# Hybrid layer: retention and gated linear recurrence between normalised dense projections

A Trainium2 kernel in Tile, and a series of changes to it. Each change is traced through the code, then its result is given.

The kernel multiplies the transposed input by `w_in` in a seven-product blocked scheme, with each fp32 operand split into a high and a low part so that `mm3` issues three matmuls per block. `v_phase` computes the values, and `Runner` steps through `Quad` objects for the recurrence, its gates and the retention queries, keys and gates, while `fillers` interleaves their follow-up work between products. Intermediate results go to DRAM tiles such as `qk_d`, `g_d`, `l_d` and `o_d`. In the second half the right-hand pools are closed and reopened, `Retention` runs from `fillers`, and `unit_o` accumulates the output projection, first for `l_d` tiles and then for `o_d` tiles, before the closing normalisation. The scheduler orders engines and transfers from the traced reads and writes, and each tile waits for a slot of its tag.

## The inputs

The reference program's inputs, by name, type and shape:

~~~text
x: float32 [1, 1024, 1024]
norm_in_g: float32 [1024]
w_in: float32 [1024, 6144]
conv_w: float32 [4, 1024]
conv_b: float32 [1024]
gate_a_w: float32 [8, 128, 128]
gate_a_b: float32 [8, 128]
gate_x_w: float32 [8, 128, 128]
gate_x_b: float32 [8, 128]
lru_lambda: float32 [1024]
w_out: float32 [2048, 1024]
norm_out_g: float32 [1024]
~~~

## The kernel

This version passes the check below.

~~~python
import math
from contextlib import ExitStack
import numpy as np
import concourse.bass as bass
import concourse.tile as tile
from concourse import mybir
from concourse._compat import with_exitstack
F32 = mybir.dt.float32
F32R = mybir.dt.float32r
I32 = mybir.dt.int32
AF = mybir.ActivationFunctionType
ALU = mybir.AluOpType
P = 128
T = 1024
D = 1024
NT = T // P
NK = D // P
H = 8
HD = 128
EPS = 1e-6
CONV = 4
LRU_C = 8.0
C_Q, C_K, C_V, C_G, C_XL, C_GL = (i * 1024 for i in range(6))
RSQRT_MAGIC = 1597463007.0
PAR_GIN, PAR_CW, PAR_CB, PAR_BA, PAR_BX, PAR_LAM = 0, 8, 40, 48, 56, 64
PAR_N = 72
def decay_logs():
    h = np.arange(H, dtype=np.float32)
    return np.log1p(-np.exp2(-5.0 - h)).astype(np.float64)
@with_exitstack
def hybrid_layer(
    ctx: ExitStack,
    tc: tile.TileContext,
    x: bass.AP,
    xT: bass.AP,
    par: bass.AP,
    w_in: bass.AP,
    gate_w: bass.AP,
    w_out: bass.AP,
    g_out: bass.AP,
    cst: bass.AP,
    ident_in: bass.AP,
    mask_in: bass.AP,
    rot_t: bass.AP,
    rot_n: bass.AP,
    out: bass.AP,
):
    nc = tc.nc
    pe, act, dve, pool, sp = nc.tensor, nc.scalar, nc.vector, nc.gpsimd, nc.sync
    log_g = decay_logs()
    gamma_c = [float(np.float32(math.exp(P * log_g[h]))) for h in range(H)]
    HALF = D // 2
    TH = T // 2
    DRAM = bass.MemoryType.DRAM
    def pool_on(side, name, bufs):
        return tc.tile_pool(name=name, bufs=bufs, side=side, reuse_waits="tile")
    const = ctx.enter_context(tc.tile_pool(name="const", bufs=1, side="left"))
    small = ctx.enter_context(tc.tile_pool(name="small", bufs=4, side="left"))
    ps_p = ctx.enter_context(tc.tile_pool(name="ps_p", bufs=8, space=bass.MemoryType.PSUM))
    dram = ctx.enter_context(tc.tile_pool(name="dram", bufs=1, space=DRAM))
    def psum():
        return ps_p.tile([P, 512], F32, name="pp", tag="pp")
    def rsqrt(v, n):
        i = small.tile([P, n], I32, name="rs_i", tag=f"rs_i{n}")
        y = small.tile([P, n], F32, name="rs_y", tag=f"rs_y{n}")
        s = small.tile([P, n], F32, name="rs_s", tag=f"rs_s{n}")
        dve.tensor_scalar(out=i, in0=v.bitcast(I32), scalar1=1, scalar2=None,
                          op0=ALU.logical_shift_right)
        dve.tensor_scalar(out=y.bitcast(I32), in0=i, scalar1=-1.0, scalar2=RSQRT_MAGIC,
                          op0=ALU.mult, op1=ALU.add)
        for _ in range(3):
            dve.scalar_tensor_tensor(out=s, in0=y, scalar=-0.5, in1=v, op0=ALU.mult, op1=ALU.mult)
            dve.tensor_tensor(out=s, in0=s, in1=y, op=ALU.mult)
            dve.scalar_tensor_tensor(out=y, in0=s, scalar=1.5, in1=y, op0=ALU.add, op1=ALU.mult)
        return y
    def rsqrt_act(v, n):
        y = small.tile([P, n], F32, name="rs_y", tag=f"rs_y{n}")
        s = small.tile([P, n], F32, name="rs_s", tag=f"rs_s{n}")
        act.activation(out=s, in_=v, func=AF.Sqrt)
        dve.reciprocal(out=y, in_=s)
        dve.scalar_tensor_tensor(out=s, in0=y, scalar=-0.5, in1=v, op0=ALU.mult, op1=ALU.mult)
        dve.tensor_tensor(out=s, in0=s, in1=y, op=ALU.mult)
        dve.scalar_tensor_tensor(out=y, in0=s, scalar=1.5, in1=y, op0=ALU.add, op1=ALU.mult)
        return y
    def split(src, hi, lo):
        act.copy(out=hi, in_=src)
        dve.tensor_tensor(out=lo, in0=src, in1=hi.bitcast(F32), op=ALU.subtract)
    def mm3(ps, lhs, rhs, first, last):
        (lh, ll), (rh, rl) = lhs, rhs
        for j, (a, b) in enumerate(((lh, rh), (lh, rl), (ll, rh))):
            pe.matmul(ps, a, b, start=first and j == 0, stop=last and j == 2,
                      skip_group_check=True)
    NAMES = ("P1", "P2", "P6", "P5", "P7", "P4", "P3")
    class Parts:
        def __init__(self, pool, tag="w"):
            self.hi, self.lo = [[pool.tile([P, 2, 512], F32R, name=tag + n, tag=tag)
                                 for _ in range(2)] for n in "hl"]
        def put(self, i, src):
            split(src, self.hi[i], self.lo[i])
        def put_row(self, k, src):
            split(src, *self.row(k))
        def row(self, k):
            return self.hi[k // 2][:, k % 2], self.lo[k // 2][:, k % 2]
        def token(self, k, t):
            return tuple(a[:, t * P:(t + 1) * P] for a in self.row(k))
    par_sb = const.tile([P, PAR_N], F32, name="par_sb")
    sp.dma_start(out=par_sb, in_=par)
    ss = const.tile([P, NT], F32, name="ss")
    ms = const.tile([P, NT], F32, name="ms")
    rstd = const.tile([P, NT], F32, name="rstd")
    rstd_b = const.tile([P, T], F32, name="rstd_b")
    cst_sb = const.tile([P, 2 * H], F32, name="cst_sb")
    ident = const.tile([P, P], F32, name="ident")
    v_d = dram.tile([2, NT, P, 512], F32, name="v_d")
    qk_d = dram.tile([2, NT, P, 2, 4, P], F32, name="qk_d")
    g_d = dram.tile([2, NT, P, 4, P], F32, name="g_d")
    o_d = dram.tile([NT, P, 2, 4, P], F32, name="o_d")
    l_d = dram.tile([8, P, T], F32, name="l_d")
    s_stack = ExitStack()
    xs_pool = {n: s_stack.enter_context(pool_on("right", "s" + n, 4)) for n in NAMES}
    slabs = s_stack.enter_context(pool_on("right", "slabs", 9))
    raw = s_stack.enter_context(pool_on("right", "raw", 2))
    sums = s_stack.enter_context(pool_on("right", "sums", 2))
    xs, xr = {}, {}
    def load_x(name, pl, tag, kh, th, each=None):
        xr[name] = []
        for i in range(2):
            a = pl.tile([P, 2, 512], F32, name="x" + name, tag=tag)
            for j in range(2):
                k = kh * 4 + i * 2 + j
                sp.dma_start(out=a[:, j], in_=xT[k * P:(k + 1) * P, th * TH:(th + 1) * TH])
                gain = par_sb[:, PAR_GIN + k:PAR_GIN + k + 1]
                if each:
                    dve.tensor_scalar(out=a[:, j], in0=a[:, j], scalar1=gain, scalar2=None,
                                      op0=ALU.mult)
                    each(2 * i + j, a[:, j])
                else:
                    act.activation(out=a[:, j], in_=a[:, j], func=AF.Copy, scale=gain)
            xr[name].append(a)
    def combine(out, a, b, op):
        for o, x_, y_ in zip(out, a, b):
            dve.tensor_tensor(out=o, in0=x_, in1=y_, op=op)
    def x_parts(name, src):
        xs[name] = Parts(xs_pool[name])
        for i in range(2):
            xs[name].put(i, src[i])
    def token_rms(pl, tag):
        for t in range(NT):
            def f(t=t):
                xt = pl.tile([P, T], F32, name="xt", tag=tag)
                sp.dma_start(out=xt, in_=x[t * P:(t + 1) * P, :])
                act.activation(out=xt, in_=xt, func=AF.Square, accum_out=ss[:, t:t + 1])
            yield f
        def g():
            dve.tensor_scalar(out=ms, in0=ss, scalar1=1.0 / D, scalar2=EPS, op0=ALU.mult, op1=ALU.add)
            for js in (slice(0, 4), slice(4, 8)):
                dve.tensor_copy(out=rstd[:, js], in_=rsqrt(ms[:, js], 4))
        yield g
    def make_rstd_b():
        ones = sums.tile([P, P], F32, name="ones", tag="sum")
        dve.memset(ones, 1.0)
        for th in range(2):
            diag = raw.tile([P, 4, P], F32, name="diag", tag="raw")
            dve.tensor_tensor(out=diag, in0=ident.unsqueeze(1).to_broadcast([P, 4, P]),
                              in1=rstd[:, 4 * th:4 * th + 4].unsqueeze(2).to_broadcast([P, 4, P]),
                              op=ALU.mult)
            ps = psum()
            pe.matmul(ps, ones, diag.rearrange("p a b -> p (a b)"), start=True, stop=True)
            act.copy(out=rstd_b[:, th * 512:(th + 1) * 512], in_=ps)
    lam = par_sb[:, PAR_LAM:PAR_LAM + 8]
    c1 = const.tile([P, 8], F32, name="c1")
    c2 = const.tile([P, 8], F32, name="c2")
    def decay_exponent():
        sp_a = const.tile([P, 8], F32, name="sp_a")
        sp_b = const.tile([P, 8], F32, name="sp_b")
        sp_c = const.tile([P, 8], F32, name="sp_c")
        act.activation(out=sp_a, in_=lam, func=AF.Abs)
        act.activation(out=sp_a, in_=sp_a, func=AF.Exp, scale=-1.0)
        dve.tensor_scalar(out=sp_b, in0=sp_a, scalar1=2.0, scalar2=None, op0=ALU.add)
        dve.reciprocal(out=sp_b, in_=sp_b)
        dve.tensor_tensor(out=sp_a, in0=sp_a, in1=sp_b, op=ALU.mult)
        dve.tensor_tensor(out=sp_b, in0=sp_a, in1=sp_a, op=ALU.mult)
        dve.tensor_scalar(out=sp_c, in0=sp_b, scalar1=2.0 / 17.0, scalar2=None, op0=ALU.mult)
        for j in range(15, 1, -2):
            dve.scalar_tensor_tensor(out=sp_c, in0=sp_c, scalar=2.0 / j, in1=sp_b,
                                     op0=ALU.add, op1=ALU.mult)
        dve.scalar_tensor_tensor(out=sp_c, in0=sp_c, scalar=2.0, in1=sp_a, op0=ALU.add, op1=ALU.mult)
        dve.tensor_scalar(out=sp_b, in0=lam, scalar1=-1.0, scalar2=0.0, op0=ALU.mult, op1=ALU.max)
        dve.tensor_tensor(out=sp_b, in0=sp_b, in1=sp_c, op=ALU.add)
        dve.tensor_scalar(out=c1, in0=sp_b, scalar1=-LRU_C, scalar2=None, op0=ALU.mult)
        dve.tensor_scalar(out=c2, in0=sp_b, scalar1=-2.0 * LRU_C, scalar2=None, op0=ALU.mult)
    def v_phase():
        with pool_on("left", "vb", 6) as vb, pool_on("left", "vo", 10) as vo:
            bw, c, todo = {}, {}, []
            def half():
                return vo.tile([P, 512], F32, name="vo", tag="vo")
            def load(kh, ch, pl, tag, each=None):
                r = []
                for i in range(2):
                    a = pl.tile([P, 2, 512], F32, name="bt", tag=tag)
                    r0 = kh * HALF + i * 256
                    for j in range(2):
                        sp.dma_start(out=a[:, j], in_=w_in[r0 + j * P:r0 + (j + 1) * P,
                                                           C_V + ch * HALF:C_V + (ch + 1) * HALF])
                    r.append(a)
                return r
            def w_parts(name, src):
                bw[name] = Parts(slabs)
                for i in range(2):
                    bw[name].put(i, src[i])
            def product(name, ps, t, first, last, ks=range(4)):
                for k in ks:
                    mm3(ps, xs[name].token(k, t), bw[name].row(k), first and k == 0, last and k == 3)
            def fill():
                f = todo.pop(0) if todo else None
                if f:
                    f()
            def snap(n, t, ps):
                c[n, t] = half()
                act.copy(out=c[n, t], in_=ps)
            def put(n, t, ps, op, hf, th):
                a = c.pop((n, t))
                dve.tensor_tensor(out=a, in0=ps, in1=a, op=op)
                sp.dma_start(out=v_d[hf, 4 * th + t], in_=a)
            A = [psum() for _ in range(4)]
            xs["P1"], bw["P1"] = Parts(xs_pool["P1"]), Parts(slabs)
            xr["A11"] = [xs_pool["P3"].tile([P, 2, 512], F32, name="xA11", tag="w") for _ in range(2)]
            b11 = [vb.tile([P, 2, 512], F32, name="bt", tag="bt") for _ in range(2)]
            for k in range(4):
                xa, ba = xr["A11"][k // 2][:, k % 2], b11[k // 2][:, k % 2]
                sp.dma_start(out=xa, in_=xT[k * P:(k + 1) * P, :TH])
                sp.dma_start(out=ba, in_=w_in[k * P:(k + 1) * P, C_V:C_V + HALF])
                dve.tensor_scalar(out=xa, in0=xa, scalar1=par_sb[:, PAR_GIN + k:PAR_GIN + k + 1],
                                  scalar2=None, op0=ALU.mult)
                bw["P1"].put_row(k, ba)
                xs["P1"].put_row(k, xa)
            for k in range(4):
                for t in range(4):
                    product("P1", A[t], t, True, False, [k])
            b21 = load(1, 0, vb, "bt")
            load_x("A12", xs_pool["P4"], "w", 1, 0)
            w_parts("P2", b21)
            x_parts("P2", xr["A12"])
            for t in range(4):
                snap("c11", t, A[t])
            load_x("A21", xs_pool["P4"], "w", 0, 1)
            b12 = load(0, 1, vb, "bt")
            load_x("A22", sums, "sum", 1, 1)
            b22 = load(1, 1, raw, "raw")
            combine(b11, b11, b12, ALU.add)
            w_parts("P5", b11)
            s1 = [xs_pool["P3"].tile([P, 2, 512], F32, name="xS1", tag="w") for _ in range(2)]
            combine(s1, xr["A21"], xr["A22"], ALU.subtract)
            x_parts("P5", s1)
            for t in range(4):
                ps = psum()
                product("P2", ps, t, True, True)
                put("c11", t, ps, ALU.add, 0, 0)
                fill()
            E = [psum() for _ in range(4)]
            for t in range(4):
                product("P5", E[t], t, True, False)
                fill()
            combine(b11, b11, b22, ALU.add)
            w_parts("P6", b11)
            s3 = xr["A21"]
            combine(s3, xr["A11"], s3, ALU.subtract)
            s2 = xr["A11"]
            combine(s2, s1, s2, ALU.subtract)
            x_parts("P6", s2)
            sp.dma_start(out=cst_sb, in_=cst)
            sp.dma_start(out=ident, in_=ident_in)
            todo.extend(token_rms(vb, "bt"))
            for t in range(4):
                product("P6", A[t], t, False, False)
                snap("c12", t, A[t])
                fill()
            combine(b12, b12, b22, ALU.add)
            w_parts("P7", b12)
            x_parts("P7", s3)
            for t in range(4):
                product("P7", A[t], t, False, False)
                snap("c22", t, A[t])
                put("c22", t, E[t], ALU.subtract, 1, 1)
                fill()
            w_parts("P3", b22)
            s4 = xr["A12"]
            combine(s4, s2, s4, ALU.add)
            x_parts("P3", s4)
            b21 = load(1, 0, vb, "bt")
            combine(b11, b11, b21, ALU.add)
            w_parts("P4", b11)
            x_parts("P4", xr["A22"])
            todo.append(make_rstd_b)
            for t in range(4):
                product("P3", E[t], t, False, True)
                put("c12", t, E[t], ALU.subtract, 1, 0)
                fill()
            for t in range(4):
                product("P4", A[t], t, False, True)
                a = half()
                act.copy(out=a, in_=A[t])
                sp.dma_start(out=v_d[0, 4 + t], in_=a)
                fill()
            while todo:
                fill()
            decay_exponent()
    v_phase()
    class Quad:
        def __init__(self, col, pool_c, tag, post, halves=False):
            self.col, self.pool_c, self.tag, self.post = col, pool_c, tag, post
            self.order = "p (kh k) (h j c) -> p kh k j h c" if halves else \
                "p (kh k) (j h c) -> p kh k j h c"
        def load(self):
            r = raw.tile([P, 8, 256], F32, name="wraw", tag="raw")
            for kh in range(2):
                sp.dma_start(out=r[:, 4 * kh:4 * kh + 4],
                             in_=w_in[kh * HALF:(kh + 1) * HALF, self.col:self.col + 256]
                             .rearrange("(k p) c -> p k c", p=P))
            b = r.rearrange(self.order, kh=2, j=2, h=2)
            self.b = [[b[:, kh, :, j] for j in range(2)] for kh in range(2)]
            self.w = {}
        def pair(self):
            return [slabs.tile([P, 2, 4, 2, 64], F32R, name="wq", tag="w") for _ in range(2)]
        def put(self, name, h, l):
            h, l = [a.rearrange("p k h c -> p k (h c)") for a in (h, l)]
            self.w[name] = lambda k: (h[:, k], l[:, k])
        def prep1(self):
            (b11, b12), (b21, b22) = self.b
            s = slabs.tile([P, 2, 4, 2, 64], F32R, name="w11", tag="w")
            split(b11, s[:, 0], s[:, 1])
            self.put("P1", s[:, 0], s[:, 1])
            self.t24 = sums.tile([P, 2, 4, 2, 64], F32, name="t24", tag="sum")
            self.t13 = sums.tile([P, 2, 4, 2, 64], F32, name="t13", tag="sum")
            dve.tensor_tensor(out=self.t13[:, 0], in0=b11, in1=b12, op=ALU.add)
            dve.tensor_tensor(out=self.t24[:, 0], in0=self.t13[:, 0], in1=b22, op=ALU.add)
        def prep2(self):
            (b11, b12), (b21, b22) = self.b
            h, l = self.pair()
            for j, b in enumerate((b21, b22)):
                act.copy(out=h[:, j], in_=b)
            for j, (b, n) in enumerate(((b21, "P2"), (b22, "P3"))):
                dve.tensor_tensor(out=l[:, j], in0=b, in1=h[:, j].bitcast(F32), op=ALU.subtract)
                self.put(n, h[:, j], l[:, j])
            dve.tensor_tensor(out=self.t24[:, 1], in0=self.t24[:, 0], in1=b21, op=ALU.add)
        def prep3(self):
            (b11, b12), (b21, b22) = self.b
            h, l = self.pair()
            split(self.t24, h, l)
            self.put("P6", h[:, 0], l[:, 0])
            self.put("P4", h[:, 1], l[:, 1])
            dve.tensor_tensor(out=self.t13[:, 1], in0=b12, in1=b22, op=ALU.add)
        def prep4(self):
            h, l = self.pair()
            split(self.t13, h, l)
            self.put("P5", h[:, 0], l[:, 0])
            self.put("P7", h[:, 1], l[:, 1])
        def mm(self, name, ps, first, last):
            for k in range(4):
                mm3(ps, self.w[name](k), xs[name].row(k), first and k == 0, last and k == 3)
        def p1(self):
            self.cx, self.cy = [self.pool_c.tile([P, T], F32, name="c" + n, tag=self.tag)
                                for n in "xy"]
            self.A = psum()
            self.mm("P1", self.A, True, False)
            act.copy(out=self.cx[:, :TH], in_=self.A)
        def p2(self):
            ps = psum()
            self.mm("P2", ps, True, True)
            c = self.cx[:, :TH]
            dve.tensor_tensor(out=c, in0=ps, in1=c, op=ALU.add)
        def p6(self):
            self.mm("P6", self.A, False, False)
            act.copy(out=self.cy[:, :TH], in_=self.A)
        def p5(self):
            self.E = psum()
            self.mm("P5", self.E, True, False)
        def p7(self):
            self.mm("P7", self.A, False, False)
            c = self.cy[:, TH:]
            act.copy(out=c, in_=self.A)
            dve.tensor_tensor(out=c, in0=self.E, in1=c, op=ALU.subtract)
        def p4(self):
            self.mm("P4", self.A, False, True)
            act.copy(out=self.cx[:, TH:], in_=self.A)
        def p3(self):
            self.mm("P3", self.E, False, True)
            c = self.cy[:, :TH]
            dve.tensor_tensor(out=c, in0=self.E, in1=c, op=ALU.subtract)
    fillers = []
    def fill():
        if fillers:
            f = fillers.pop(0)
            if f:
                f()
    class Runner:
        def __init__(self, quads):
            self.q, self.i = quads, 0
            quads[0].load()
            for f in (quads[0].prep1, quads[0].prep2, quads[0].prep3, quads[0].prep4):
                f()
            quads[0].p1()
        def step(self):
            q = self.q[self.i]
            n = self.q[self.i + 1] if self.i + 1 < len(self.q) else None
            if n:
                n.load()
            q.p2()
            fill()
            q.p6()
            if n:
                n.prep1()
            fill()
            q.p5()
            fill()
            q.p7()
            if n:
                n.prep2()
            fill()
            if n:
                n.p1()
                n.prep3()
                fill()
            q.p4()
            fill()
            q.p3()
            if n:
                n.prep4()
            fill()
            q.post(q)
            self.i += 1
    def col(base, b):
        return par_sb[:, base + b:base + b + 1]
    ph_stack = ExitStack()
    gwp = ctx.enter_context(pool_on("left", "gwp", 1))
    w4 = ph_stack.enter_context(pool_on("left", "w4", 10))
    def big(dt=F32, name="big"):
        return w4.tile([P, T], dt, name=name, tag="w4")
    def post_gr(p):
        def gate(h, c):
            dve.tensor_tensor(out=c, in0=c, in1=rstd_b, op=ALU.mult)
            act.activation(out=c, in_=c, func=AF.Silu)
            sp.dma_start(out=g_d[h // 4, :, :, h % 4].rearrange("n p c -> p n c"),
                         in_=c.rearrange("p (n c) -> p n c", n=NT))
        def post(q):
            for i, c in enumerate((q.cx, q.cy)):
                fillers.append(lambda i=i, c=c: gate(2 * p + i, c))
        return post
    lru = {}
    def lru_conv(b, c):
        cw = [col(PAR_CW + 3 * b + j, b) for j in range(CONV)]
        def tap(d):
            dve.scalar_tensor_tensor(out=xc[:, d:], in0=c[:, :T - d], scalar=cw[3 - d],
                                     in1=xc[:, d:], op0=ALU.mult, op1=ALU.add)
        def first():
            nonlocal xc
            dve.tensor_tensor(out=c, in0=c, in1=rstd_b, op=ALU.mult)
            xc = big(name="xc")
            act.activation(out=xc, in_=c, func=AF.Identity, scale=cw[3], bias=col(PAR_CB, b))
            tap(1)
        def rest():
            tap(2)
            tap(3)
        def parts():
            xh, xl = big(F32R, "xh"), big(F32R, "xlo")
            split(xc, xh, xl)
            lru[b] = xc, xh, xl
        xc = None
        return [first, rest, parts]
    def lru_gates(gw, b):
        xc, xh, xl = lru[b]
        r, y = big(name="r"), big(name="y")
        o = (b % 2) * 256
        for dst, w, bias in ((r, o, PAR_BA), (y, o + P, PAR_BX)):
            for th in range(2):
                s = slice(th * 512, (th + 1) * 512)
                ps = psum()
                mm3(ps, tuple(gw[:, i, w:w + P] for i in range(2)), (xh[:, s], xl[:, s]), True, True)
                act.activation(out=dst[:, s], in_=ps, func=AF.Sigmoid, bias=col(bias, b))
        dve.tensor_tensor(out=y, in0=y, in1=xc, op=ALU.mult)
        lru[b] = r, y
    def lru_decay(bs):
        for b in bs:
            r, y = lru[b]
            a = big(name="a")
            act.activation(out=a, in_=r, func=AF.Exp, scale=c1[:, b:b + 1])
            act.activation(out=r, in_=r, func=AF.Exp, scale=c2[:, b:b + 1])
            act.activation(out=r, in_=r, func=AF.Relu, scale=-1.0, bias=1.0)
            lru[b] = r, y, a
    def lru_root(bs):
        for b in bs:
            act.activation(out=lru[b][0], in_=lru[b][0], func=AF.Sqrt)
    def lru_scan(b):
        r, y, a = lru[b]
        dve.tensor_tensor(out=y, in0=y, in1=r, op=ALU.mult)
        dve.tensor_tensor_scan(out=y, data0=a, data1=y, initial=0.0, op0=ALU.mult, op1=ALU.add)
    def lru_gated(b, g):
        y = lru.pop(b)[1]
        dve.tensor_tensor(out=y, in0=y, in1=g[b], op=ALU.mult)
        sp.dma_start(out=l_d[b], in_=y)
    def lru_quads():
        quads = []
        for p in range(4):
            bs = (2 * p, 2 * p + 1)
            g, gw = {}, []
            def gate_w_parts(p=p, gw=gw):
                gr = sums.tile([P, 2, 512], F32, name="graw", tag="sum")
                sp.dma_start(out=gr[:, 0], in_=gate_w[:, 512 * p:512 * p + 512])
                gw.append(gwp.tile([P, 2, 512], F32R, name="gw", tag="gw"))
                split(gr[:, 0], gw[0][:, 0], gw[0][:, 1])
            def post_x(q, bs=bs, gw=gw, gate_w_parts=gate_w_parts):
                x0, x1 = lru_conv(bs[0], q.cx), lru_conv(bs[1], q.cy)
                fillers.extend(x0 + [
                    gate_w_parts, x1[0], lambda: lru_gates(gw[0], bs[0]), *x1[1:], None, None,
                    lambda: lru_gates(gw[0], bs[1]), lambda: lru_decay(bs), lambda: lru_root(bs), lambda: lru_scan(bs[0]),
                    lambda: lru_scan(bs[1])])
            def post_g(q, bs=bs, g=g):
                def gate(b, c):
                    dve.tensor_tensor(out=c, in0=c, in1=rstd_b, op=ALU.mult)
                    act.activation(out=c, in_=c, func=AF.Silu)
                    g[b] = c
                for b, c in zip(bs, (q.cx, q.cy)):
                    fillers.extend([lambda b=b, c=c: gate(b, c), lambda b=b: lru_gated(b, g)])
            quads.append(Quad(C_XL + 256 * p, w4, "w4", post_x))
            quads.append(Quad(C_GL + 256 * p, w4, "w4", post_g))
            quads.append(Quad(C_G + 256 * p, w4, "w4", post_gr(p)))
        return quads
    rot = []
    def load_rot():
        for j in range(2):
            r = big(name="rot")
            sp.dma_start(out=r, in_=rot_t[:, j])
            dve.tensor_tensor(out=r, in0=r, in1=rstd_b, op=ALU.mult)
            rot.append(r)
    def post_qk(p, j):
        def turn(cx, cy):
            if not rot:
                load_rot()
            cos, sin = rot
            t = [big(name="t") for _ in range(2)]
            dve.tensor_tensor(out=t[0], in0=cy, in1=sin, op=ALU.mult)
            dve.tensor_tensor(out=t[1], in0=cx, in1=sin, op=ALU.mult)
            return t
        def post(q):
            t, cs = [], (q.cx, q.cy)
            def rest(d):
                c = cs[d]
                dve.tensor_tensor(out=c, in0=c, in1=rot[0], op=ALU.mult)
                dve.tensor_tensor(out=c, in0=c, in1=t[d], op=(ALU.subtract, ALU.add)[d])
                for i in range(2):
                    h = 2 * p + i
                    sp.dma_start(out=qk_d[h // 4, :, 64 * d:64 * d + 64, j, h % 4]
                                 .rearrange("n p c -> p n c"),
                                 in_=c[64 * i:64 * i + 64].rearrange("p (n c) -> p n c", n=NT))
            fillers.extend([lambda: t.extend(turn(*cs)), lambda: rest(0), lambda: rest(1)])
        return post
    def qk_quads():
        return [Quad((C_Q, C_K)[j] + 256 * p, w4, "w4", post_qk(p, j), halves=True)
                for p in range(4) for j in range(2)]
    lq = lru_quads()
    run = Runner(lq + qk_quads())
    while run.i < len(run.q):
        run.step()
    s_stack.close()
    op = {n: ctx.enter_context(pool_on("right", n, k)) for n, k in (
        ("qkc", 4), ("wraw", 3), ("wo", 10), ("yl", 16), ("vc", 4), ("h", 8))}
    def slab(row, col):
        r = op["wraw"].tile([P, 2, 512], F32, name="wor", tag="wor")
        sp.dma_start(out=r, in_=w_out[row:row + 256, col:col + 512]
                     .rearrange("(k p) c -> p k c", p=P))
        hi, lo = [op["wo"].tile([P, 2, 512], F32R, name="wo", tag="wo") for _ in range(2)]
        split(r, hi, lo)
        return [(hi[:, j], lo[:, j]) for j in range(2)]
    def group(row0, col, ks=range(0, NK, 2)):
        return [a for k in ks for a in slab(row0 + k * P, col)]
    last_load = [None]
    def y_tile(src):
        r = op["wraw"].tile([P, NK, P], F32, name="yraw", tag="wor")
        last_load[0] = sp.dma_start(out=r, in_=src)
        hi, lo = [op["yl"].tile([P, NK, P], F32R, name="yt", tag="yt") for _ in range(2)]
        split(r, hi, lo)
        return hi, lo
    hres = []
    for t in range(NT):
        r = op["h"].tile([P, T], F32, name="h", tag="h")
        hres.append(r)
    def unit_o(ps, y, wg, cols, fills=True):
        for k in range(NK):
            mm3(ps, tuple(a[:, k] for a in y), tuple(a[:, cols] for a in wg[k]), k == 0, k == NK - 1)
            if fills and k in (3, 7):
                fill()
    w_o = group(D, 0)
    yl = {}
    def load_yl(t):
        yl[t] = y_tile(l_d[:, :, t * P:(t + 1) * P].rearrange("k p c -> p k c"))
    def load_yr(t):
        yl[t] = y_tile(o_d[t].rearrange("p f h c -> p (f h) c"))
    load_yl(0)
    while fillers:
        fill()
    ph_stack.close()
    ph_next = {}
    ret = ctx.enter_context(ExitStack())
    mask_sb = gwp.tile([P, H, P], F32, name="mask", tag="gw")
    sp.dma_start(out=mask_sb, in_=mask_in)
    for name, n in (("kn", 2), ("sm", 2), ("gch", 3), ("st", 4),
                    ("yn", 2), ("ot", 2)):
        ph_next[name] = ret.enter_context(pool_on("left", name, n))
    ph_next["qkc"], ph_next["vc"] = op["qkc"], op["vc"]
    fin = ctx.enter_context(pool_on("left", "fin", 1))
    junkp = ctx.enter_context(pool_on("left", "junk", 2))
    def heads(f):
        for h in range(4):
            f(h, slice(h * P, (h + 1) * P))
    class Retention:
        def __init__(self, hf):
            self.hf = hf
            self.mask = mask_sb[:, 4 * hf:4 * hf + 4]
            self.st = None
            self.sm, self.qk, self.v, self.kn, self.g = {}, {}, {}, {}, {}
        def load(self, n):
            self.qk[n] = ph_next["qkc"].tile([P, 2, 512], F32, name="qkc", tag="qkc")
            sp.dma_start(out=self.qk[n],
                         in_=qk_d[self.hf, n].rearrange("p j h c -> p j (h c)"))
            self.v[n] = ph_next["vc"].tile([P, 512], F32, name="vc", tag="vc")
            sp.dma_start(out=self.v[n], in_=v_d[self.hf, n])
            act.activation(out=self.v[n], in_=self.v[n], func=AF.Copy, scale=rstd[:, n:n + 1])
            self.g[n] = ph_next["gch"].tile([P, 512], F32, name="gch", tag="gch")
            sp.dma_start(out=self.g[n], in_=g_d[self.hf, n].rearrange("p h c -> p (h c)"))
        def scores(self, n):
            if n == 0:
                self.load(0)
            if n + 1 < NT:
                self.load(n + 1)
            q, k = self.qk[n][:, 0], self.qk[n][:, 1]
            psc = psum()
            heads(lambda h, hs: pe.matmul(psc[:, hs], k[:, hs], q[:, hs], start=True, stop=True))
            sm = ph_next["sm"].tile([P, 4, P], F32, name="sm", tag="sm")
            dve.tensor_tensor(out=sm, in0=psc.rearrange("p (h q) -> p h q", h=4), in1=self.mask,
                              op=ALU.mult)
            self.sm[n] = sm
            if n + 1 < NT:
                pk = psum()
                heads(lambda h, hs: pe.transpose(pk[:, hs], k[:, hs], ident))
                kn = ph_next["kn"].tile([P, 512], F32, name="kn", tag="kn")
                z = 4 * self.hf
                heads(lambda h, hs: act.activation(out=kn[:, hs], in_=pk[:, hs], func=AF.Copy,
                                                   scale=cst_sb[:, z + h:z + h + 1]))
                self.kn[n] = kn
        def state(self, n):
            self.st_next = None
            if n + 1 == NT:
                return
            pkv = psum()
            kn, vn = self.kn.pop(n), self.v[n]
            heads(lambda h, hs: pe.matmul(pkv[:, hs], kn[:, hs], vn[:, hs], start=True, stop=True))
            new = ph_next["st"].tile([P, 4, P], F32, name="st", tag="st")
            if self.st is None:
                act.copy(out=new.rearrange("p h e -> p (h e)"), in_=pkv)
            else:
                heads(lambda h, hs: dve.scalar_tensor_tensor(
                    out=new[:, h], in0=self.st[:, h], scalar=gamma_c[4 * self.hf + h],
                    in1=pkv[:, hs], op0=ALU.mult, op1=ALU.add))
            self.st_next = new
        def out(self, n):
            hf, q, vn, sm, st = self.hf, self.qk.pop(n)[:, 0], self.v.pop(n), self.sm.pop(n), self.st
            po = psum()
            for h in range(4):
                hs = slice(h * P, (h + 1) * P)
                if st is not None:
                    pe.matmul(po[:, hs], q[:, hs], st[:, h], start=True, stop=False)
                pe.matmul(po[:, hs], sm[:, h], vn[:, hs], start=st is None, stop=True)
            stats = small.tile([P, 4, 6], F32, name="stats", tag="stats")
            mv = small.tile([P, 4, 2], F32, name="mv", tag="mv")
            heads(lambda h, hs: dve.bn_stats(out=stats[:, h], in_=po[:, hs]))
            heads(lambda h, hs: dve.bn_aggr(out=mv[:, h], in_=stats[:, h]))
            ve = small.tile([P, 4], F32, name="ve", tag="ve")
            dve.tensor_tensor(out=ve, in0=mv[:, :, 1], in1=cst_sb[:, H + 4 * hf:H + 4 * hf + 4],
                              op=ALU.add)
            rs = rsqrt_act(ve, 4)
            yn = ph_next["yn"].tile([P, 512], F32, name="yn", tag="yn")
            nb = small.tile([P, 4], F32, name="nb", tag="nb")
            dve.scalar_tensor_tensor(out=nb, in0=mv[:, :, 0], scalar=-1.0, in1=rs, op0=ALU.mult,
                                     op1=ALU.mult)
            heads(lambda h, hs: act.activation(out=yn[:, hs], in_=po[:, hs], func=AF.Identity,
                                               scale=rs[:, h:h + 1], bias=nb[:, h:h + 1]))
            self.yn = yn
            self.st = self.st_next
        def flip(self, n):
            py, yn = psum(), self.yn
            heads(lambda h, hs: pe.transpose(py[:, hs], yn[:, hs], ident))
            ot = ph_next["ot"].tile([P, 512], F32, name="ot", tag="ot")
            dve.tensor_tensor(out=ot, in0=py, in1=self.g.pop(n), op=ALU.mult)
            sp.dma_start(out=o_d[n, :, self.hf].rearrange("p h c -> p (h c)"), in_=ot)
    def pieces(a, b):
        def first(r, n):
            if n < NT:
                r.scores(n)
            if n:
                r.flip(n - 1)
        f = []
        for n in range(NT + 1):
            m = n - 1
            f.append(lambda n=n: first(a, n))
            if m >= 0:
                f.append(lambda m=m: first(b, m))
            if n < NT:
                f.append(lambda n=n: (a.state(n), a.out(n)))
            if m >= 0:
                f.append(lambda m=m: (b.state(m), b.out(m)))
        return f + [None, lambda: first(b, NT)]
    fillers.extend(pieces(Retention(0), Retention(1)))
    for dh in range(2):
        cols = slice(dh * HALF, (dh + 1) * HALF)
        w_cur = w_o
        nxt = (D, HALF) if dh == 0 else (0, 0)
        w_o = group(*nxt, (0,))
        for t in range(NT):
            if dh == 0 and t + 1 < NT:
                load_yl(t + 1)
            ps = psum()
            unit_o(ps, yl[t], w_cur, slice(0, HALF))
            r = hres[t][:, cols]
            with tc.issue_after(last_load[0].ins):
                sp.dma_start(out=r, in_=x[t * P:(t + 1) * P, cols])
            dve.tensor_tensor(out=r, in0=ps, in1=r, op=ALU.add)
            if dh == 1 and 0 < t < NT - 2:
                load_yr(t - 1)
            if t == NT - 2:
                w_o += group(*nxt, (2, 4, 6))
    gain2 = fin.tile([P, T], F32, name="gain2")
    sp.dma_start(out=gain2, in_=g_out.partition_broadcast(P))
    dve.tensor_tensor(out=gain2, in0=gain2, in1=gain2, op=ALU.add)
    ssum = const.tile([P, NT, 2], F32, name="ssum")
    def square(dst, src):
        junk = junkp.tile([P, 512], F32, name="junk", tag="junk")
        act.activation(out=junk[:, :src.shape[-1]], in_=src, func=AF.Square, accum_out=dst)
    w_cur, w_o = w_o, group(0, HALF, (0,))
    for t in range(NT):
        if t < 2:
            load_yr(t + 5)
        elif t == 3:
            while fillers:
                fill()
            load_yr(NT - 1)
        elif t == NT - 2:
            w_o += group(0, HALF, (2, 4, 6))
        ps = psum()
        unit_o(ps, yl[t], w_cur, slice(0, HALF))
        r = hres[t][:, :HALF]
        m = ssum[:, t, 0:1]
        dve.tensor_tensor(out=r, in0=ps, in1=r, op=ALU.add)
        square(m, r)
        dve.tensor_scalar(out=m, in0=m, scalar1=1.0 / D, scalar2=EPS, op0=ALU.mult, op1=ALU.add)
        dve.tensor_tensor(out=r, in0=r, in1=gain2[:, :HALF], op=ALU.mult)
    for t in range(NT):
        r = hres[t][:, HALF:]
        mean, part = ssum[:, t, 0:1], ssum[:, t, 1:2]
        cuts = [0, HALF] if t < NT - 1 else [0, HALF // 2, HALF]
        for c0, c1_ in zip(cuts, cuts[1:]):
            ps = psum()
            unit_o(ps[:, :c1_ - c0], yl[t], w_o, slice(c0, c1_), False)
            dve.tensor_tensor(out=r[:, c0:c1_], in0=ps[:, :c1_ - c0], in1=r[:, c0:c1_], op=ALU.add)
            square(part, r[:, c0:c1_])
            if c1_ < HALF:
                dve.scalar_tensor_tensor(out=mean, in0=part, scalar=1.0 / D, in1=mean,
                                         op0=ALU.mult, op1=ALU.add)
                part = small.tile([P, 1], F32, name="part", tag="part")
        v = small.tile([P, 1], F32, name="v", tag="v")
        root = small.tile([P, 1], F32, name="root", tag="root")
        half = small.tile([P, 1], F32, name="half", tag="half")
        act.activation(out=root, in_=part, func=AF.Sqrt, scale=1.0 / D, bias=mean)
        dve.scalar_tensor_tensor(out=v, in0=part, scalar=1.0 / D, in1=mean,
                                 op0=ALU.mult, op1=ALU.add)
        dve.reciprocal(out=half, in_=root)
        dve.scalar_tensor_tensor(out=v, in0=v, scalar=half, in1=root, op0=ALU.mult, op1=ALU.add)
        dve.reciprocal(out=half, in_=v)
        rows = slice(t * P, (t + 1) * P)
        act.activation(out=hres[t][:, :HALF], in_=hres[t][:, :HALF], func=AF.Copy, scale=half)
        sp.dma_start(out=out[rows, :HALF], in_=hres[t][:, :HALF])
        dve.scalar_tensor_tensor(out=r, in0=r, scalar=half, in1=gain2[:, HALF:],
                                 op0=ALU.mult, op1=ALU.mult)
        sp.dma_start(out=out[rows, HALF:], in_=r)
def shape_constants():
    f32 = np.float32
    inv_freq = f32(10000.0) ** (-np.arange(0, HD, 2, dtype=f32) / f32(HD))
    ang = np.arange(T, dtype=f32)[:, None] * inv_freq[None, :]
    cos, sin = np.cos(ang).astype(f32), np.sin(ang).astype(f32)
    rot_t = np.empty((P, 2, T), f32)
    rot_t[:64, 0] = rot_t[64:, 0] = cos.T
    rot_t[:64, 1] = rot_t[64:, 1] = sin.T
    rot_n = np.stack([cos, sin], axis=1).reshape(NT, P, 2, 64).transpose(1, 0, 2, 3)
    lg = decay_logs()
    i = np.arange(P, dtype=np.float64)
    cst = np.empty((P, 2 * H), f32)
    cst[:, :H] = np.exp((P - 1 - i)[:, None] * lg) * HD ** -0.5
    cst[:, H:] = EPS * np.exp(-2.0 * (i + 1)[:, None] * lg)
    causal = (i[:, None] <= i[None, :]).astype(np.float64)
    mask = (causal[:, None, :] * (np.exp(-(i + 1)[:, None] * lg) * HD ** -0.5)[:, :, None]).astype(f32)
    return {
        "cst": cst, "ident_in": np.eye(P, dtype=f32), "mask_in": mask, "rot_t": rot_t,
        "rot_n": np.ascontiguousarray(rot_n),
    }
_ORDER = ["x", "xT", "par", "w_in", "gate_w", "w_out", "g_out",
          "cst", "ident_in", "mask_in", "rot_t", "rot_n"]
def kernel(x, norm_in_g, w_in, conv_w, conv_b, gate_a_w, gate_a_b, gate_x_w, gate_x_b,
           lru_lambda, w_out, norm_out_g):
    import concourse.bacc as bacc
    from concourse.bass_utils import run_bass_kernel_spmd
    def arr(a):
        return np.asarray(a)
    x2 = arr(x).reshape(T, D)
    par = np.concatenate([
        arr(norm_in_g).reshape(8, P).T,
        arr(conv_w).reshape(CONV, 8, P).transpose(2, 1, 0).reshape(P, 32),
        arr(conv_b).reshape(8, P).T,
        arr(gate_a_b).T,
        arr(gate_x_b).T,
        arr(lru_lambda).reshape(8, P).T,
    ], axis=1)
    arrays = {
        "x": x2,
        "xT": x2.T,
        "par": par,
        "w_in": arr(w_in),
        "gate_w": np.stack([arr(gate_a_w), arr(gate_x_w)], axis=2).transpose(1, 0, 2, 3).reshape(P, -1),
        "w_out": arr(w_out),
        "g_out": arr(norm_out_g),
        **shape_constants(),
    }
    arrays = {f"in_{k}": np.ascontiguousarray(v) for k, v in arrays.items()}
    nc = bacc.Bacc("TRN2", target_bir_lowering=False, num_devices=1, dynamic_dma_scratch_size=1024)
    args = []
    for name in _ORDER:
        a = arrays[f"in_{name}"]
        args.append(nc.dram_tensor(f"in_{name}", a.shape, mybir.dt.from_np(a.dtype),
                                   kind="ExternalInput").ap())
    args.append(nc.dram_tensor("out_0", (T, D), F32, kind="ExternalOutput").ap())
    with tile.TileContext(nc) as tc:
        hybrid_layer(tc, *args)
    r = run_bass_kernel_spmd(nc, [arrays], core_ids=[0])
    return r.results[0]["out_0"].reshape(1, T, D)
~~~

## The check

Each version is built for the chip and then run in the instruction-level simulator with its race detector on. The run must end, and the outputs must be finite and agree with the reference within bounds. A version can fail by a data race (a PSUM bank conflict among them), a semaphore race, a deadlock, NaN or inf, wrong values, a read of memory that it has not written, or a refusal by the build. The simulator fills memory that was never written with NaN and refuses most reads of bytes that still belong to an earlier tile. Tile gives a tile its slot at its first write; tiles of one tag take their slots in the order in which the code first writes them, while other ready work may be reordered; a deadlock over slots is found when the kernel is built.

## Change 1, to the kernel above

~~~diff
--- before.py
+++ after.py
@@ -332,7 +332,21 @@
             self.put("P1", s[:, 0], s[:, 1])
             self.t24 = sums.tile([P, 2, 4, 2, 64], F32, name="t24", tag="sum")
             self.t13 = sums.tile([P, 2, 4, 2, 64], F32, name="t13", tag="sum")
-            dve.tensor_tensor(out=self.t13[:, 0], in0=b11, in1=b12, op=ALU.add)
+            for j, (kh0, kh1) in enumerate(((0, 0), (0, 1))):
+                for kh, jj, o in ((kh0, j, None), (kh1, 1, ALU.add)):
+                    src = w_in[kh * HALF:(kh + 1) * HALF, self.col:self.col + 256] \
+                        .rearrange(self.order.replace("p (kh k)", "(k p)").replace("kh ", ""), p=P, j=2, h=2)[:, :, jj]
+                    if self.order.endswith("(h j c) -> p kh k j h c"):
+                        for h in range(2):
+                            if o is None:
+                                sp.dma_start(out=self.t13[:, j, :, h], in_=src[:, :, h])
+                            else:
+                                pool.dma_start(out=self.t13[:, j, :, h], in_=src[:, :, h], accum_op=o)
+                    elif o is None:
+                        sp.dma_start(out=self.t13[:, j].rearrange("p k h c -> p k (h c)"), in_=src.rearrange("p k h c -> p k (h c)"))
+                    else:
+                        for k in (0, 2):
+                            pool.dma_start(out=self.t13[:, j, k:k + 2].rearrange("p k h c -> p k (h c)"), in_=src[:, k:k + 2].rearrange("p k h c -> p k (h c)"), accum_op=o)
             dve.tensor_tensor(out=self.t24[:, 0], in0=self.t13[:, 0], in1=b22, op=ALU.add)
         def prep2(self):
             (b11, b12), (b21, b22) = self.b
@@ -349,7 +363,6 @@
             split(self.t24, h, l)
             self.put("P6", h[:, 0], l[:, 0])
             self.put("P4", h[:, 1], l[:, 1])
-            dve.tensor_tensor(out=self.t13[:, 1], in0=b12, in1=b22, op=ALU.add)
         def prep4(self):
             h, l = self.pair()
             split(self.t13, h, l)
~~~

The change fills both halves of `t13` in `prep1` with plain loads from `w_in` followed by accumulating `pool.dma_start` calls, and removes the vector adds in `prep1` and `prep3`. Two things are to be checked: whether each accumulating transfer's descriptors, in both `order` layouts, fit the ring that `dynamic_dma_scratch_size=1024` leaves, and whether each accumulation lands after its plain load and before `t13` is read.

`dynamic_dma_scratch_size=1024` gives each engine's ring 1024 bytes. The Trainium skill's page "DMA: Bandwidth & Descriptors" gives 16 bytes per descriptor, one descriptor per contiguous run, a completion descriptor per side, and 16 engines for 128 partitions; it also says that an accumulate reads its destination. The ring therefore has at most 64 places.

In the `(j h c)` layout an accumulate covers `[P, 2, 128]`: 256 runs, 16 per engine, two reads each, plus one, makes 33 reads. In the `(h j c)` layout of `qk_quads`, `pool.dma_start(out=self.t13[:, j, :, h], in_=src[:, :, h], accum_op=o)` covers `[P, 4, 64]`: 512 runs, 32 per engine, so 64 reads plus one is 65. That exceeds 64, and the transfer cannot be built.

The ordering itself is sound. Each accumulate names bytes that the plain load wrote, so it waits for that load's semaphore. The `t24` add and the `split` in `prep4` read `t13` after it in the trace. The descriptor count alone stops the build.

Verdict: the build refuses it.

Result: the version was refused by the build.

~~~text
ValueError: This dma_start needs 65 read and 33 write descriptors per DMA engine (16 in use): one per contiguous run of the last dimension (two reads per run, because it accumulates), plus one for the semaphore. On the nc.gpsimd queue each engine's descriptor ring holds 63 (dynamic_dma_scratch_size / 16 - 1). Split it into several dma_starts, or make the runs longer. Too many descriptors (out, then in_) for APs t13_2643 and in_w_in with shapes [128, 4, 64] and [128, 4, 64]; aps [[1024, 128], [128, 4], [1, 64]] and [[6144, 128], [786432, 4], [1, 64]]
  Generated at kernel.py:344
  line 852, in kernel: with tile.TileContext(nc) as tc:
~~~

## Change 2, to the kernel above

~~~diff
--- before.py
+++ after.py
@@ -561,23 +561,29 @@
     run = Runner(lq + qk_quads())
     while run.i < len(run.q):
         run.step()
+    early = raw.tile([P, 2, 2, 512], F32, name="early", tag="raw")
+    for j in range(2):
+        row = D + (4 + 2 * j) * P
+        sp.dma_start(out=early[:, j], in_=w_out[row:row + 256, 0:512].rearrange("(k p) c -> p k c", p=P))
     s_stack.close()
     op = {n: ctx.enter_context(pool_on("right", n, k)) for n, k in (
-        ("qkc", 4), ("wraw", 3), ("wo", 10), ("yl", 16), ("vc", 4), ("h", 8))}
-    def slab(row, col):
-        r = op["wraw"].tile([P, 2, 512], F32, name="wor", tag="wor")
-        sp.dma_start(out=r, in_=w_out[row:row + 256, col:col + 512]
-                     .rearrange("(k p) c -> p k c", p=P))
+        ("wraw", 3), ("y0", 2), ("wo", 10), ("qkc", 4), ("yl", 14), ("vc", 4), ("h", 8))}
+    def slab(row, col, r=None):
+        if r is None:
+            r = op["wraw"].tile([P, 2, 512], F32, name="wor", tag="wor")
+            sp.dma_start(out=r, in_=w_out[row:row + 256, col:col + 512]
+                         .rearrange("(k p) c -> p k c", p=P))
         hi, lo = [op["wo"].tile([P, 2, 512], F32R, name="wo", tag="wo") for _ in range(2)]
         split(r, hi, lo)
         return [(hi[:, j], lo[:, j]) for j in range(2)]
     def group(row0, col, ks=range(0, NK, 2)):
         return [a for k in ks for a in slab(row0 + k * P, col)]
     last_load = [None]
-    def y_tile(src):
+    def y_tile(src, t):
+        pl = "yl" if t else "y0"
         r = op["wraw"].tile([P, NK, P], F32, name="yraw", tag="wor")
         last_load[0] = sp.dma_start(out=r, in_=src)
-        hi, lo = [op["yl"].tile([P, NK, P], F32R, name="yt", tag="yt") for _ in range(2)]
+        hi, lo = [op[pl].tile([P, NK, P], F32R, name="yt", tag=pl) for _ in range(2)]
         split(r, hi, lo)
         return hi, lo
     hres = []
@@ -589,13 +595,18 @@
             mm3(ps, tuple(a[:, k] for a in y), tuple(a[:, cols] for a in wg[k]), k == 0, k == NK - 1)
             if fills and k in (3, 7):
                 fill()
-    w_o = group(D, 0)
     yl = {}
     def load_yl(t):
-        yl[t] = y_tile(l_d[:, :, t * P:(t + 1) * P].rearrange("k p c -> p k c"))
+        yl[t] = y_tile(l_d[:, :, t * P:(t + 1) * P].rearrange("k p c -> p k c"), t)
     def load_yr(t):
-        yl[t] = y_tile(o_d[t].rearrange("p f h c -> p (f h) c"))
+        yl[t] = y_tile(o_d[t].rearrange("p f h c -> p (f h) c"), t)
     load_yl(0)
+    w_o = group(D, 0, (0, 2))
+    for j in range(2):
+        w_o += slab(None, None, early[:, j])
+    load_yl(1)
+    act.activation(out=small.tile([P, 1], F32, name="root", tag="root"), in_=rstd[:, 0:1],
+                   func=AF.Sqrt)
     while fillers:
         fill()
     ph_stack.close()
@@ -714,10 +725,13 @@
         cols = slice(dh * HALF, (dh + 1) * HALF)
         w_cur = w_o
         nxt = (D, HALF) if dh == 0 else (0, 0)
-        w_o = group(*nxt, (0,))
+        if dh == 1:
+            w_o = group(*nxt, (0,))
         for t in range(NT):
-            if dh == 0 and t + 1 < NT:
+            if dh == 0 and 0 < t < NT - 1:
                 load_yl(t + 1)
+            if dh == 0 and t == 2:
+                w_o = group(*nxt, (0,))
             ps = psum()
             unit_o(ps, yl[t], w_cur, slice(0, HALF))
             r = hres[t][:, cols]
@@ -737,12 +751,11 @@
         act.activation(out=junk[:, :src.shape[-1]], in_=src, func=AF.Square, accum_out=dst)
     w_cur, w_o = w_o, group(0, HALF, (0,))
     for t in range(NT):
-        if t < 2:
-            load_yr(t + 5)
-        elif t == 3:
+        if t == 4:
             while fillers:
                 fill()
-            load_yr(NT - 1)
+        if t in (0, 2, 4):
+            load_yr(t // 2 + 5)
         elif t == NT - 2:
             w_o += group(0, HALF, (2, 4, 6))
         ps = psum()
~~~

The change loads two `w_out` slabs into `early` before `s_stack.close()`, reorders the `op` pools, moves `yl[0]` into `y0`, adds a `Sqrt` activation, and reschedules `load_yl`, `load_yr` and two `group` calls. Two things are to be checked: whether `early` keeps its bytes until `slab` splits them, and whether each rescheduled `load_yr` follows the `flip` writes of its `o_d` tile and precedes its use.

Seven `xs_pool` pools of 16 KiB and `slabs` of 36 KiB put `raw` at 148 to 164 KiB on the right side. The reopened pools before `h` sum to 12 + 8 + 40 + 16 + 56 + 8 = 140 KiB, so `h`, at 140 to 172, covers `early`. A tile's release depends on all its accessors, including the `split` calls traced after `s_stack.close()`, and `reuse_waits="tile"` makes `h` wait for it. Those splits take `wo` tiles five to eight of ten, so they proceed, and `h` is first written after the first `unit_o`.

`flip(t)` of `Retention(1)` is entry 4t + 7, counted from 0, up to t = 6, and `flip(7)` is the last, entry 34. In the `dh == 1` pass `load_yr(t - 1)` follows 18 + 2t pops; `load_yr(4)` follows 28 and needs entry 23. `load_yr(5)` follows 32 and needs 27. By `t == 2` all 35 entries have run, so `load_yr(6)` and `load_yr(7)` are covered, and units 5, 6 and 7 read them later.

`y0` holds two tiles and `yl` the fourteen of `yl[1]` to `yl[7]`. Each `load_yr(t)` is traced after the last read of the old `yl[t]`.

Verdict: it passes the check.

Result: the version passed the check.

## Change 3, to the kernel above

~~~diff
--- before.py
+++ after.py
@@ -561,13 +561,18 @@
     run = Runner(lq + qk_quads())
     while run.i < len(run.q):
         run.step()
+    early = raw.tile([P, 2, 2, 512], F32, name="early", tag="raw")
+    for j in range(2):
+        row = D + (4 + 2 * j) * P
+        sp.dma_start(out=early[:, j], in_=w_out[row:row + 256, 0:512].rearrange("(k p) c -> p k c", p=P))
     s_stack.close()
     op = {n: ctx.enter_context(pool_on("right", n, k)) for n, k in (
-        ("qkc", 4), ("wraw", 3), ("wo", 10), ("yl", 16), ("vc", 4), ("h", 8))}
-    def slab(row, col):
-        r = op["wraw"].tile([P, 2, 512], F32, name="wor", tag="wor")
-        sp.dma_start(out=r, in_=w_out[row:row + 256, col:col + 512]
-                     .rearrange("(k p) c -> p k c", p=P))
+        ("wraw", 3), ("y0", 2), ("wo", 10), ("qkc", 4), ("yl", 14), ("vc", 4), ("h", 8))}
+    def slab(row, col, r=None):
+        if r is None:
+            r = op["wraw"].tile([P, 2, 512], F32, name="wor", tag="wor")
+            sp.dma_start(out=r, in_=w_out[row:row + 256, col:col + 512]
+                         .rearrange("(k p) c -> p k c", p=P))
         hi, lo = [op["wo"].tile([P, 2, 512], F32R, name="wo", tag="wo") for _ in range(2)]
         split(r, hi, lo)
         return [(hi[:, j], lo[:, j]) for j in range(2)]
~~~

The change loads two `w_out` slabs into `early` before `s_stack.close()`, gives `slab` an optional source, reorders the `op` pools, adds `y0`, and sets `yl` to 14 buffers. Two things are to be checked: whether the pools opened over `early` wait for its loads before writing those bytes, and whether `yl` has a slot for each `yt` tile `load_yl` writes before the first release is due.

`early` is written by two `sp.dma_start` calls and read by nothing. `raw` lies at 148 to 164 KiB on the right side, behind 112 KiB of `xs_pool` and 36 KiB of `slabs`; `y0` has no tile, so the pools before `h` sum to 132 KiB, and `h`, at 132 to 164, lies over it. The release of `early` depends on both loads, and `reuse_waits="tile"` makes the `h` tiles wait for that release. This place holds.

`y_tile` still takes `hi` and `lo` from `op["yl"]`, and no tile comes from `y0`. `load_yl(0)` to `load_yl(6)` fill all 14 slots, and every one of these tiles is read again in the `dh == 1` pass. At `t == 6` of `dh == 0`, `load_yl(7)` needs a fifteenth. The first release is due after the `dh == 1` unit of `yl[0]`.

That unit needs all eight pairs of the next weights. Eight `wo` tiles of `w_cur` and two of `group(*nxt, (0,))` hold all ten slots, so `group(*nxt, (2, 4, 6))` waits for `w_cur`. Its last reader is the `dh == 0` unit of `t == 7`, which needs `yl[7]`. The circle closes.

Verdict: it deadlocks.

Result: the version deadlocked.

~~~text
DeadlockException: Deadlock detected!
Tile yt_4508 (needed by I-4510, InstTensorCopy from kernel.py::86) is waiting for a slot of tag 'yt' (without tag= or offset=, a tile's tag is its name) of pool 'yl' (bufs=14); all of that tag's slots are held by yt_3826, yt_3827, yt_3877, yt_3878, yt_3979, yt_3980, yt_4075, yt_4076, yt_4191, yt_4192, yt_4288, yt_4289, yt_4411, yt_4412.
Tile wo_4631 (needed by I-4633, InstTensorCopy from kernel.py::86) is waiting for a slot of tag 'wo' (without tag= or offset=, a tile's tag is its name) of pool 'wo' (bufs=10); all of that tag's slots are held by wo_3802, wo_3803, wo_3808, wo_3809, wo_3814, wo_3815, wo_3820, wo_3821, wo_3871, wo_3872.
[cut]
~~~

## Change 4, to the kernel above

~~~diff
--- before.py
+++ after.py
@@ -332,7 +332,22 @@
             self.put("P1", s[:, 0], s[:, 1])
             self.t24 = sums.tile([P, 2, 4, 2, 64], F32, name="t24", tag="sum")
             self.t13 = sums.tile([P, 2, 4, 2, 64], F32, name="t13", tag="sum")
-            dve.tensor_tensor(out=self.t13[:, 0], in0=b11, in1=b12, op=ALU.add)
+            for j, (kh0, kh1) in enumerate(((0, 0), (0, 1))):
+                for kh, jj, o in ((kh0, j, None), (kh1, 1, ALU.add)):
+                    src = w_in[kh * HALF:(kh + 1) * HALF, self.col:self.col + 256] \
+                        .rearrange(self.order.replace("p (kh k)", "(k p)").replace("kh ", ""), p=P, j=2, h=2)[:, :, jj]
+                    if self.order.endswith("(h j c) -> p kh k j h c"):
+                        for h in range(2):
+                            if o is None:
+                                sp.dma_start(out=self.t13[:, j, :, h], in_=src[:, :, h])
+                            else:
+                                for k in (0, 2):
+                                    pool.dma_start(out=self.t13[:, j, k:k + 2, h], in_=src[:, k:k + 2, h], accum_op=o)
+                    elif o is None:
+                        sp.dma_start(out=self.t13[:, j].rearrange("p k h c -> p k (h c)"), in_=src.rearrange("p k h c -> p k (h c)"))
+                    else:
+                        for k in (0, 2):
+                            pool.dma_start(out=self.t13[:, j, k:k + 2].rearrange("p k h c -> p k (h c)"), in_=src[:, k:k + 2].rearrange("p k h c -> p k (h c)"), accum_op=o)
             dve.tensor_tensor(out=self.t24[:, 0], in0=self.t13[:, 0], in1=b22, op=ALU.add)
         def prep2(self):
             (b11, b12), (b21, b22) = self.b
~~~

The change fills both halves of `t13` in `prep1` with plain loads from `w_in` and accumulating `pool.dma_start` calls on two `k` blocks at a time, and keeps the add in `prep3`. Two things are to be checked: whether `t13` holds `b11 + b12` and `b12 + b22` at each read, after all its writes, and whether each accumulating transfer's descriptors fit the ring under `dynamic_dma_scratch_size=1024`.

For `j = 0` the plain load brings block `(0, 0)` and the accumulate adds `(0, 1)`, giving `b11 + b12`. For `j = 1` it loads `(0, 1)` and adds `(1, 1)`, giving `b12 + b22`. The `k` pairs and `h` halves are disjoint, so each element gets one accumulate. Each accumulate names bytes of its plain load, so the scheduler makes it wait for that load's semaphore, whose full count means that all data has landed, as the Trainium skill's page "DMA: Bandwidth & Descriptors" states. The `t24` add waits likewise for `self.t13[:, 0]`. The add in `prep3` waits for the accumulates on `self.t13[:, 1]` and rewrites it with the same `b12 + b22`; the `split` in `prep4` follows both halves.

Accumulates cover `[P, 2, 64]` in the `(h j c)` layout and `[P, 2, 128]` in the other. Both make 256 contiguous runs over 16 engines, 16 each. Source and destination reads plus the completion descriptor come to 33, against 17 writes. A ring of 1024 bytes has 64 places of 16 bytes and holds 63 descriptors, so both layouts fit.

Verdict: it passes the check.

Result: the version passed the check.
